# A change to a kernel

A Trainium2 kernel in raw Bass. Each change is traced through the code before it is run; then its result is given, and at the end why.

## The inputs

From the reference program:

~~~python
D_MODEL = 2048
BATCH = 1
SEQ = 256
DEPTH = 1
CHUNK = 64
N_MIXERS = 2
EPS = 1e-6
GLA_HEADS = 4
GLA_KEY_WIDTH = D_MODEL // 2
GLA_VAL_WIDTH = D_MODEL
GLA_DK = GLA_KEY_WIDTH // GLA_HEADS
GLA_DV = GLA_VAL_WIDTH // GLA_HEADS
GLA_GATE_RANK = 16
GLA_GATE_TEMP = 16.0
GLA_IN_WIDTH = 2 * GLA_KEY_WIDTH + 2 * GLA_VAL_WIDTH + GLA_GATE_RANK
S5_WIDTH = D_MODEL // 2
S5_GROUP = 16
S5_GROUPS = S5_WIDTH // S5_GROUP
S5_STATE = 64
S5_DT_MIN = 1e-3
S5_DT_MAX = 1e-1
S5_EIG_CLIP = -1e-4
MLP_HIDDEN = 4 * D_MODEL
N_HEADS = 8
HEAD_DIM = 128
ATTN_W = N_HEADS * HEAD_DIM
MOBA_BLOCK = 256
MOBA_TOPK = 3
MOBA_QCHUNK = 64
N_BUCKETS = 32
MAX_DISTANCE = 128
LRU_W = D_MODEL // 2
LRU_BLOCKS = 8
LRU_BW = LRU_W // LRU_BLOCKS
LRU_CONV = 4
LRU_C = 8.0
SC_W = D_MODEL // 2
SC_CONV = 3
D_FF = 4 * D_MODEL
N_BRANCH = 3
IN_SPLITS = (ATTN_W, ATTN_W, ATTN_W, LRU_W, LRU_W, SC_W, SC_W, SC_W, N_BRANCH * D_MODEL)
N_IN = sum(IN_SPLITS)
_drawn_inputs = setup_inputs
def setup_inputs(seed=0):
    out = dict(first_inputs(seed))
    for name, value in second_inputs(seed + 1).items():
        if name != "x":
            out[name + "_2"] = value
    return out
def setup_inputs(seed=0):
    import zlib
    import numpy as np
    out = dict(_drawn_inputs(seed))
    spreads = {}
    factors = {'gla_o_norm': 5.062,
     'mlp_norm': 2.989,
     'norm_mix_g_2': 2.793,
     'gate_b_2': 8.0,
     'rel_table_2': 6.578,
     'lru_ba_2': 64.0,
     'lru_bx_2': 28.693,
     'norm_mlp_g_2': 11.793,
     'final_g_2': 7.798,
     'lru_conv_b_2': 7.747}
    for name, (base, spread) in spreads.items():
        noise = np.random.default_rng([zlib.crc32(name.encode()), seed]).standard_normal(out[name].shape)
        drawn = base * np.exp(spread * noise) if base else spread * noise
        out[name] = __import__('jax').numpy.asarray(drawn.astype(out[name].dtype))
    for name, factor in factors.items():
        out[name] = (out[name] * factor).astype(out[name].dtype)
    return out
~~~

## The kernel

This version passes the check below. Parts that the changes do not touch are left out, as marked.

~~~python
from contextlib import ExitStack, contextmanager
import numpy as np
import concourse.bass as bass
from concourse import mybir
F32 = mybir.dt.float32
F32R = mybir.dt.float32r
ALU = mybir.AluOpType
ACT = mybir.ActivationFunctionType
AX_X = mybir.AxisListType.X
P = 128
T = 256
TT = T // P
D = 2048
KT = D // P
NB = 256
UK = 4
SLOTS = 4
SPACE = 200
PAIRS = KT // 2
EPS = 1e-6
HEADS, DK, DV, CHUNK = 4, 256, 512, 64
NCH = T // CHUNK
KEYW, VALW, RANK, TEMP = 1024, 2048, 16, 16.0
HID = 4 * D
NCK = HID // D
AH, AD = 8, 128
NBUCKET, MAXDIST = 32, 128
LW, CONV, SCONV = 1024, 4, 3
LKT = LW // P
NEG = -1e30
BW = 3 * P
STREAM = [("gk", 4, 4), ("gv", 8, 4), ("gq", 4, 4), ("gr", 8, 4), ("go", 8, 4), ("m1", 64, 4),
# ... lines 33 to 40 left out
ROUNDS = _u // SLOTS
MIX_UNITS = (4, 2, 4, 2, 4, 2)
# ... lines 43 to 46 left out
ROWS = {}
# ... lines 48 to 53 left out
ROWS_A = _r
# ... lines 55 to 59 left out
ROWS_B = _r - P
CHUNK_PAIRS = [(0, 1), (0, 2), (0, 3), (1, 2), (1, 3), (2, 3)]
class Steps:
    def __init__(self, eng, sem):
        self.eng, self.sem, self.n, self.count = eng, sem, 0, 0
    def done(self, ins):
        ins.then_inc(self.sem, 1)
        self.n, self.count = self.n + 1, self.count + 1
        self.eng.wait_ge(self.sem, self.n)
    @contextmanager
    def loop(self, lo, hi, per):
        start, count = self.n, self.count
        with self.eng.Fori(lo, hi) as i:
            self.n = start + (i - lo) * per
            yield i
            assert self.count - count == per, (self.count - count, per)
        self.n, self.count = start + (hi - lo) * per, count + (hi - lo) * per
def bucket_rows():
    dist = (T - 1) - np.arange(BW)
    n = np.maximum(dist, 0)
    exact = NBUCKET // 2
    nf = np.maximum(n, 1).astype(np.float32)
    large = exact + (np.log(nf / np.float32(exact)) / np.float32(np.log(MAXDIST / exact))
                     * np.float32(NBUCKET - exact)).astype(np.int32)
    b = np.where(n < exact, n, np.minimum(large, NBUCKET - 1))
    b = np.where(dist < 0, NBUCKET, b)
    return (np.arange(NBUCKET + 1)[:, None] == b[None, :]).astype(np.float32)
def build(nc, a, out, scratch):
    ctx = ExitStack()
    top = [4352]
    def at(name, shape, dt=F32, offset=None):
        size = -(-int(np.prod(shape[1:])) * 4 // 32) * 32
        if offset is None:
            offset = top[0]
            top[0] += size
        return nc.alloc_sbuf_tensor_at(name, shape, dt, offset=offset)
    KB = 1024
    raw = at("raw", [P, SLOTS, UK, NB])
    HIGHS, LOWS = 16, SLOTS * UK * NB + 52
    wsp = at("wsp", [P, 2 * SLOTS * UK * NB + P], F32R)
    def w_part(k, slot):
        n = UK * NB
        start = HIGHS + k * LOWS + slot * n
        return wsp[:, start:start + n].rearrange("p (t n) -> p t n", t=UK)
    def both_parts(slot, t):
        row = (slot * UK + t) * NB
        return wsp[:, HIGHS:HIGHS + 2 * LOWS].rearrange("p (k n) -> p k n", k=2)[:, :, row:row + NB]
    xs = at("xs", [P, KT, 2, T], F32R)
    arena_h = top[0]
    hs = at("hs", [P, KT, 2, T], F32R)
    xres = at("xres", [P, KT, T])
    arena_z = top[0]
    mixs = at("mixs", [P, KT, 2, T], F32R)
# ... lines 113 to 146 left out
    xpad = at("xpad", [P, 2, T + CONV - 1])
    sq = at("sq", [P, 2, 2, T])
    ssq = at("ssq", [P, 2, 2, T])
    rstd = at("rstd", [P, T])
    rres = at("rres", [P, T])
    rtmp = at("rtmp", [P, T])
    rcol = at("rcol", [P, TT])
    xsum = at("xsum", [P, TT])
    xsquare = at("xsquare", [P, D], offset=arena_m)
    par = at("par", [P, 2 * P])
    stage = at("stage", [P, 2, P], offset=arena_g + 13 * KB)
    ident = at("ident", [P, P])
    ones = at("ones", [P, P])
    cst = at("cst", [P, 2])
    gmix = at("gmix", [P, KT])
    c8 = at("c8", [P, LKT])
    lam_t = at("lam_t", [P, 3, LKT])
    segm = at("segm", [P, LKT, T], offset=arena_g)
    dec = at("dec", [P, 6, LKT])
    btot = at("btot", [P, NCH, LKT])
    glow = at("glow", [P, T], F32R, offset=arena_g + 12 * KB)
    wgu = at("wgu", [P, KEYW], F32R, offset=arena_g + 8 * KB)
    wgu_raw = at("wgu_raw", [P, KEYW], offset=arena_g + 16 * KB)
    onehot = at("onehot", [NBUCKET + 1, BW], offset=arena_h + 30 * KB)
    table = at("table", [NBUCKET + 1, AH])
    amax = at("amax", [P, 2])
    asum = at("asum", [P, 2])
    ainv = at("ainv", [P, 2])
    assert top[0] <= 229344, top[0]
    def psum(name, shape):
        return ctx.enter_context(nc.psum_tensor(name, shape, F32))
    acc = psum("acc", [P, 2, 2, 2, T])
    flat = [psum(f"misc{i}", [P, 2 * T]) for i in range(4)]
    M = [m[:].rearrange("p (a b) -> p a b", a=2) for m in flat]
    def sem(name):
        return ctx.enter_context(nc.semaphore(name))
    raw_landed = [sem(f"raw_landed{i}") for i in range(SLOTS)]
    hi_done, lo_done, unit_used = sem("hi_done"), sem("lo_done"), sem("unit_used")
    corr_ready, main_read = sem("corr_ready"), sem("main_read")
    value_ready, hi_ready, split_done = sem("value_ready"), sem("hi_ready"), sem("split_done")
    f_in, f_out = sem("f_in"), sem("f_out")
    sq_ready, ssq_done, norm_mm = sem("sq_ready"), sem("ssq_done"), sem("norm_mm")
    std_done, rstd_done, ssq_clear = sem("std_done"), sem("rstd_done"), sem("ssq_clear")
    x_landed = [sem(f"x_landed{q}") for q in range(4)]
    par_landed, wg_landed, tab_landed = sem("par_landed"), sem("wg_landed"), sem("tab_landed")
    const_done, zero_done = sem("const_done"), sem("zero_done")
    gain_landed, par_mm, par_done, x_mm = sem("gain_landed"), sem("par_mm"), sem("par_done"), sem("x_mm")
    bias_mm, bias_copied, bias_out, skew_landed = (sem("bias_mm"), sem("bias_copied"),
                                                   sem("bias_out"), sem("skew_landed"))
    bias_free = sem("bias_free")
    wg_hi, wg_ready, glow_mm, glow_corr, glow_done = (sem("wg_hi"), sem("wg_ready"), sem("glow_mm"),
                                                      sem("glow_corr"), sem("glow_done"))
    wgu_clear, wgu_hi, wgu_ready = sem("wgu_clear"), sem("wgu_hi"), sem("wgu_ready")
    gate_mm, gate_abs, gate_min, gate_ln = (sem("gate_mm"), sem("gate_abs"), sem("gate_min"),
                                            sem("gate_ln"))
    rcol_mm = sem("rcol_mm")
    x_kept, diag_ready = sem("x_kept"), sem("diag_ready")
    suffix_done, suffix_exp, dec_diff, dec_done = (sem("suffix_done"), sem("suffix_exp"),
                                                   sem("dec_diff"), sem("dec_done"))
    kd_ready, sc_mm, sc_copied, o_mm, o_copied = (sem("kd_ready"), sem("sc_mm"), sem("sc_copied"),
                                                  sem("o_mm"), sem("o_copied"))
    osum_done, onorm_mm, ostd_done = sem("osum_done"), sem("onorm_mm"), sem("ostd_done")
    qk_mm, attn_max, attn_exp, attn_ready = (sem("qk_mm"), sem("attn_max"), sem("attn_exp"),
                                             sem("attn_ready"))
    at_mm, at_copied, pv_mm, ya_hi, ya_done = (sem("at_mm"), sem("at_copied"), sem("pv_mm"),
                                               sem("ya_hi"), sem("ya_done"))
    qkv_ready, xc_ready, wax_landed = sem("qkv_ready"), sem("xc_ready"), sem("wax_landed")
    ga_mm, gx_mm, ga_act, gx_act = sem("ga_mm"), sem("gx_mm"), sem("ga_act"), sem("gx_act")
    lru_v, lru_s, lru_done, lam_in, lam_out = (sem("lru_v"), sem("lru_s"), sem("lru_done"),
                                               sem("lam_in"), sem("lam_out"))
    y_mm, y_copied, y_scaled, out_done = sem("y_mm"), sem("y_copied"), sem("y_scaled"), sem("out_done")
    act_steps, dve_steps, pool_steps = sem("act_steps"), sem("dve_steps"), sem("pool_steps")
    def prm(name, j=0, n=1):
        r = ROWS[name][0] + j
        return par[:, bass.ds(r, n)] if not isinstance(r, int) else par[:, r:r + n]
    def bc(ap, n=2):
        return ap[:].unsqueeze(1).to_broadcast([P, n, T])
    def kt_of(t, k):
        return t[:, k] if isinstance(k, int) else t[:, bass.ds(k, 1)].squeeze(1)
    def pair(t, i):
        return t[:, bass.ds(2 * i, 2)] if not isinstance(i, int) else t[:, 2 * i:2 * i + 2]
    LAST = BLOCK0["m2"] + 63
    def mlp_walk(loop, name, up, down):
        b0, r0 = BLOCK0[name], ROUND0[name]
        def go(fn, c, p, **kw):
            half = 0 if fn is up else 8
            for g in range(2):
                i = 2 * p + g
                fn(c, i, b0 + 16 * c + half + i, r0 + 16 * c + half + i, g, **kw)
        go(up, 0, 0, first=True)
        with loop(1, 4, "up") as p:
            go(up, 0, p)
        with loop(0, 4, "down") as p:
            go(down, 0, p)
        with loop(1, NCK - 1, "chunk") as c:
            with loop(0, 4, "up") as p:
                go(up, c, p)
            with loop(0, 4, "down") as p:
                go(down, c, p)
        with loop(0, 4, "up") as p:
            go(up, NCK - 1, p)
        go(down, NCK - 1, 0, last=True)
        with loop(1, 3, "last") as p:
            go(down, NCK - 1, p, last=True)
        go(down, NCK - 1, 3, last=True)
    def straight_walk(names, fn):
        for name in names:
            n = next(k for s, k, _ in STREAM if s == name)
            for i in range(n):
                fn(name, i, BLOCK0[name] + i, ROUND0[name] + i, i % 2)
    def mix_walk(loop, fn):
        b0, r0 = BLOCK0["mix"], ROUND0["mix"]
        with loop(1, 5, "mix") as m:
            u = 0
            for s in range(2):
                for j, units in enumerate(MIX_UNITS):
                    g = (6 * s + j) % 2
                    fn(j, 2 * m + (s - 2), b0 + 12 * m + (6 * s + j - 12), r0 - 9 + 9 * m, u, units, g)
                    u += units
    def units_of(round_, first, n):
        return [(round_ + (first + k) // SLOTS, (first + k) % SLOTS) for k in range(n)]
    GLA_A = ["gk", "gv", "gq", "gr"]
# ... lines 269 to 276 left out
    def _(sp):
        def load(w, row, col, rnd, slot, free=False):
            src = w[bass.ds(row, UK * P), bass.ds(col, NB)].rearrange("(t p) n -> p t n", p=P)
            if not free and not (isinstance(rnd, int) and rnd == 0):
                sp.wait_ge(lo_done, SLOTS * (rnd - 1) + slot + 1)
            sp.dma_start(raw[:, slot], src).then_inc(raw_landed[slot], 16)
        def loop(lo, hi, _):
            return sp.Fori(lo, hi)
        def block_load(w, col, rnd):
            for u in range(4):
                load(w, UK * P * u, col, rnd, u)
        def parameters(names):
            for name in names:
                r, k = ROWS[name]
                sp.dma_start(stage[r % P:r % P + k, r // P], a[name].rearrange("(r p) -> r p", p=P)).then_inc(par_landed, 16)
# ... lines 292 to 304 left out
        def straight(name, i, b, rnd, g):
            if name == "gk" and i < 2:
                return
            w, col = w_cols[name]
            block_load(a[w], col + i * NB, rnd)
        straight_walk(GLA_A + ["go"], straight)
        def up(c, i, b, rnd, g, first=False):
            block_load(w_up[0], c * D + i * NB, rnd)
        def down(c, i, b, rnd, g, last=False):
            for u in range(4):
                load(w_up[1], c * D + UK * P * u, i * NB, rnd, u)
# ... lines 316 to 322 left out
        def straight2(name, i, b, rnd, g):
            w, col = w_cols[name]
            block_load(a[w], col + i * NB, rnd)
            if (name, i) == ("k", 0):
                sp.wait_ge(unit_used, SLOTS * ROUND0["q"])
                for k, g in enumerate(("lru_wa_2", "lru_wx_2")):
                    sp.dma_start(wax[:, k], a[g].rearrange("g p n -> p g n")).then_inc(wax_landed, 16)
        straight_walk(L2_A, straight2)
        def mix(j, n, b, rnd, first, units, g):
            slots = units_of(rnd, first, units)
            if j % 2 == 0:
                for k, (r, s) in enumerate(slots):
                    load(a["w_in_2"], UK * P * k, 8192 + (j // 2) * D + n * NB, r, s)
            else:
                w = a[("w_attn_o_2", "w_lru_o_2", "w_sc_o_2")[j // 2]]
                load(w, UK * P, n * NB, *slots[1])
                load(w, 0, n * NB, *slots[0], free=True)
# ... lines 340 to 350 left out
    def _(pool):
        own = Steps(pool, pool_steps)
        own.done(pool.memset(ident[:], 0.0))
        pool.affine_select(out=ident[:], in_=ident[:], compare_op=ALU.not_equal, fill=1.0, base=0,
                           pattern=[[-1, P]], channel_multiplier=1).then_inc(const_done, 1)
        pool.memset(ones[:], 1.0).then_inc(const_done, 1)
        pool.memset(cst[:, 0:1], EPS).then_inc(const_done, 1)
        pool.memset(cst[:, 1:2], 1.0).then_inc(const_done, 1)
        for norm in range(5):
            two = norm == 2
            if norm:
                pool.wait_ge(norm_mm, norm)
                own.done(pool.memset(ssq[:], 0.0))
                with pool.Fori(0, PAIRS) as i:
                    pool.wait_ge(sq_ready, 8 * (norm - 1) + i + 1)
                    if norm > 1:
                        pool.wait_ge(ssq_done, 8 * (norm - 1) + i)
                    else:
                        pool.wait_ge(ssq_done, i)
                    for k in range(1 + two):
# ... lines 371 to 386 left out
    def _(pe):
        def loop(lo, hi, _):
            return pe.Fori(lo, hi)
        BROKEN = {"gk": (1, 2, 3), "gv": (0, 1), "gq": (0, 2, 3), "gr": (0, 1, 2, 3), "k": (1,), "v": (0,), "xr": range(4),
                  "scc": range(4), "scx": range(4), "br": (0,)}
        def spacer(to):
            pe.matmul(to[:, 0:SPACE], xs[:, 0, 0, 0:P], xs[:, 0, 0, 0:SPACE], start=True, stop=True, skip_group_check=True)
        def gemm(b, units, g, x, ready, k0=0, tokens_out=False, mid=None, before=None, mid_unit=2, spaced=False):
            if not (isinstance(b, int) and b < 2):
                pe.wait_ge(main_read, b - 1)
            for u, (rnd, slot) in enumerate(units):
                if before:
                    before(u)
                pe.wait_ge(lo_done, SLOTS * rnd + slot + 1)
                for s, v in ready(u):
                    pe.wait_ge(s, v)
                for t in range(UK):
                    k = UK * u + t
                    start, stop = k == 0, (u == len(units) - 1 and t == UK - 1)
                    for j in range(2):
                        cols = slice(j * P, j * P + P)
                        if tokens_out:
                            pe.matmul(acc[:, g, j], x[:, k0 + k, 0, cols], both_parts(slot, t), start=start,
                                      stop=False, skip_group_check=True)
                            ins = pe.matmul(acc[:, g, j, 1], x[:, k0 + k, 1, cols], w_part(0, slot)[:, t],
                                            start=False, stop=stop, skip_group_check=True)
                        else:
                            pe.matmul(acc[:, g, j], w_part(0, slot)[:, t, cols], x[:, k0 + k], start=start,
                                      stop=False, skip_group_check=True)
                            ins = pe.matmul(acc[:, g, j, 1], w_part(1, slot)[:, t, cols], x[:, k0 + k, 0],
                                            start=False, stop=stop, skip_group_check=True)
                        if t == j == 0:
                            if spaced and u == 0:
                                spacer(acc[:, g, 1, 0])
                            if mid and u == mid_unit + 1:
                                spacer(flat[1])
                ins.then_inc(unit_used, 1)
                if mid and u == mid_unit:
                    mid()
        def norm(n, two=False):
            def run():
                pe.wait_ge(ssq_done, 8 * n)
                for s, v in {1: [(ostd_done, HEADS)], 2: [(std_done, 2)], 3: [(gx_act, 4)]}[n]:
                    pe.wait_ge(s, v)
                for k in range(1 + two):
                    for j in range(2):
                        ins = pe.matmul(M[0][:, k], ones[:], ssq[:, k, j], start=(j == 0), stop=(j == 1),
                                        skip_group_check=True)
                ins.then_inc(norm_mm, 1)
            return run
        def split_upto(base):
            return lambda u: [(split_done, base + 2 * (u + 1))]
        pe.wait_ge(const_done, 2)
        pe.wait_ge(gain_landed, 16)
        pe.transpose(M[3][:, 0, 0:KT], stage[0:KT, 0], ident[0:KT, 0:KT]).then_inc(par_mm, 1)
        def inputs(u):
            for i in ((0, 1, 2, 3, 4, 5), (6, 7), (), ())[u]:
                if i % 2 == 0:
                    pe.wait_ge(x_landed[i // 2], 16)
                if i == 3:
                    pe.wait_ge(par_done, 1)
                if i >= 4:
                    pe.wait_ge(split_done, i - 3)
                    if i % 2 == 0:
                        pe.wait_ge(x_kept, i // 2 - 1)
                for t in range(2):
                    for j in range(TT):
                        k = 2 * i + t
                        ins = pe.transpose(M[i % 4][:, t, j * P:(j + 1) * P], xtok[:, j, k * P:(k + 1) * P], ident[:])
                ins.then_inc(x_mm, 1)
        def first_norm():
            pe.wait_ge(diag_ready, 1)
            pe.wait_ge(x_kept, 4)
            pe.wait_ge(const_done, 2)
            for j in range(TT):
                ins = pe.matmul(M[0][:, 0, j * P:(j + 1) * P], ones[:], h[:, 0, j * P:(j + 1) * P], start=True, stop=True,
                                skip_group_check=True)
            ins.then_inc(norm_mm, 1)
            pe.wait_ge(par_landed, 16 * (len(ROWS) - 1))
            pe.wait_ge(split_done, PAIRS)
            pe.transpose(M[3][:, 0, 0:ROWS_A], stage[0:ROWS_A, 0], ident[0:ROWS_A, 0:ROWS_A])
            pe.transpose(M[3][:, 1, 0:ROWS_B], stage[0:ROWS_B, 1], ident[0:ROWS_B, 0:ROWS_B]).then_inc(par_mm, 1)
        def hooks(name, i):
            if (name, i) == ("gv", 0):
                pe.wait_ge(zero_done, 3)
                pe.wait_ge(tab_landed, 32)
                pe.wait_ge(gate_min, 2)
                pe.wait_ge(gate_abs, 2)
                pe.matmul(flat[3][0:AH, 0:BW], table[:], onehot[:], start=True, stop=True).then_inc(bias_mm, 1)
            if (name, i) == ("gk", 1):
                pe.wait_ge(wg_ready, 1)
                for k in range(KT):
                    ins = pe.matmul(M[1], wgs[:, k].rearrange("p a b -> p (a b)"), xs[:, k], start=(k == 0),
                                    stop=(k == KT - 1), skip_group_check=True)
                ins.then_inc(glow_mm, 1)
            if name == "gk" and i in (2, 3):
                pe.wait_ge(glow_done, 1)
                pe.wait_ge(wgu_ready, 1)
                pe.wait_ge(par_done, 2)
                if i == 3:
                    pe.wait_ge(gate_min, 1)
                    pe.wait_ge(gate_abs, 1)
                for f in range(4):
                    ft = 4 * (i - 2) + f
                    ins = pe.matmul(M[2 + f // 2][:, f % 2], wgu[:, ft * P:(ft + 1) * P], glow[:],
                                    start=True, stop=True, skip_group_check=True)
                ins.then_inc(gate_mm, 1)
            step = {"gq": i, "gr": 4 + i}.get(name, 99)
            if 1 <= step <= 4:
                hd = step - 1
                pe.wait_ge(kd_ready, hd + 1)
                if hd:
                    pe.wait_ge(sc_copied, hd)
                for cs in range(NCH):
                    rows = slice((cs % 2) * CHUNK, (cs % 2) * CHUNK + CHUNK)
                    for ct in range(cs, NCH):
                        for dt in range(2):
                            if ct == cs:
                                keys = kT[:, 2 * hd + dt, cs * CHUNK:(cs + 1) * CHUNK]
                            else:
                                keys = keys_dec[:, hd % 2, dt, CHUNK_PAIRS.index((cs, ct))]
                            ins = pe.matmul(M[1][rows, cs // 2, ct * CHUNK:(ct + 1) * CHUNK], keys,
                                            qT[:, 2 * hd + dt, ct * CHUNK:(ct + 1) * CHUNK],
                                            start=(dt == 0), stop=(dt == 1), skip_group_check=True)
                ins.then_inc(sc_mm, 1)
            if 2 <= step <= 5:
                hd = step - 2
                pe.wait_ge(sc_copied, hd + 1)
                pe.wait_ge(bias_copied, 1)
                if hd:
# ... lines 517 to 535 left out
        def straight(name, i, b, rnd, g):
            mid = first_norm if (name, i) == ("gk", 1) else None
            before = inputs if (name, i) == ("gk", 0) else None
            gemm(b, units_of(rnd, 0, 4), g, xs, split_upto(PAIR0["x1"]), tokens_out=(name == "gv"), mid=mid,
                 before=before, mid_unit=3, spaced=i in BROKEN.get(name, ()))
            hooks(name, i)
        straight_walk(GLA_A, straight)
        def out_proj(name, x, base):
            r0, b0 = ROUND0[name], BLOCK0[name]
            with pe.Fori(0, 4) as p:
                for g in range(2):
                    gemm(b0 + 2 * p + g, units_of(r0 + 2 * p + g, 0, 4), g, x, split_upto(base))
        out_proj("go", hs, PAIR0["gr"])
        def mlp(name, x_base, h_base, norm_no, final):
            def up(c, i, b, rnd, g, first=False):
                gemm(b, units_of(rnd, 0, 4), g, xs, split_upto(x_base),
                     mid=norm(norm_no) if first and g == 0 else None)
            def down(c, i, b, rnd, g, last=False):
                gemm(b, units_of(rnd, 0, 4), g, hs, split_upto(h_base + 8 * c), spaced=last and final and not (isinstance(i, int) and i < 2))
                if last and final:
                    y_transpose(i)
            mlp_walk(loop, name, up, down)
        def y_transpose(i):
            if isinstance(i, int) and i == 0:
                return
            pe.wait_ge(value_ready, FINAL0 - PAIRS + i)
            if not (isinstance(i, int) and i == 1):
                pe.wait_ge(y_copied, i - 1)
            for t in range(2):
                for j in range(TT):
                    ins = pe.transpose(M[1][:, j, t * P:(t + 1) * P], h[:, t, j * P:(j + 1) * P], ident[:])
            ins.then_inc(y_mm, 1)
        mlp("m1", PAIR0["xm1"], PAIR0["h1"], 1, False)
        def hooks2(name, i):
# ... lines 570 to 601 left out
            if 4 <= s < 12:
# ... lines 603 to 609 left out
                for j in range(2):
                    ins = pe.matmul(M[0][:, j], wax[:, kind, 2 * li + j], xc[:, 2 * li + j], start=True, stop=True,
                                    skip_group_check=True)
                ins.then_inc(gx_mm if kind else ga_mm, 1)
        def straight2(name, i, b, rnd, g):
            mid = norm(2, two=True) if (name, i) == ("q", 0) else None
            gemm(b, units_of(rnd, 0, 4), g, xs, split_upto(PAIR0["x2"]), tokens_out=(name == "v"), mid=mid,
                 spaced=i in BROKEN.get(name, ()))
            hooks2(name, i)
        straight_walk(L2_A, straight2)
        def mix(j, n, b, rnd, first, units, g):
            if j % 2 == 0:
                gemm(b, units_of(rnd, first, units), g, xs, lambda u: [])
            else:
                x, k0 = ((hs, 0), (hs, LKT), (ycs, 0))[j // 2]
                gemm(b, units_of(rnd, first, units), g, x,
                     lambda u: [(split_done, PAIR0["mix"])] + ([(ya_done, AH)] if j == 1 else []), k0=k0)
        mix_walk(loop, mix)
        out_proj("lo", mixs, PAIR0["mix"])
# ... lines 629 to 631 left out
        for j in range(TT):
            for k in range(2):
                ins = pe.matmul(M[0][:, 0, 2 * j:2 * j + 2], ssq[:, 0, k, j * P:(j + 1) * P], ones[:, 0:2], start=(k == 0),
                                stop=(k == 1), skip_group_check=True)
        ins.then_inc(norm_mm, 1)
    def look_ahead(rnd, first, n):
        return units_of(rnd + 1, first, n)
    def is_past_end(rnd):
        return isinstance(rnd, int) and rnd >= ROUNDS
    @block.scalar
    def _(act):
        own = Steps(act, act_steps)
        PER = {"up": 0, "down": 0, "chunk": 0, "last": 0, "mix": 0}
        def loop(lo, hi, kind):
            return own.loop(lo, hi, PER[kind])
        def split_hi(rnd, slot):
            if is_past_end(rnd):
                return
            act.wait_ge(raw_landed[slot], 16 * (rnd + 1))
            if not (isinstance(rnd, int) and rnd == 0):
                act.wait_ge(unit_used, SLOTS * (rnd - 1) + slot + 1)
            act.activation(w_part(0, slot), raw[:, slot], ACT.Copy).then_inc(hi_done, 1)
        def evac(b, rnd, first, n, g):
            ahead = look_ahead(rnd, first, n)
            for r, s in ahead[:-1]:
                split_hi(r, s)
            r, s = units_of(rnd, first, n)[-1]
            act.wait_ge(unit_used, SLOTS * r + s + 1)
            act.activation(corr[:, g], acc[:, g, :, 1], ACT.Copy).then_inc(corr_ready, 1)
            split_hi(*ahead[-1])
        def emit(pair_no, dst, i, src=h):
            act.wait_ge(value_ready, pair_no + 1 - PAIRS)
            act.activation(pair(dst, i)[:, :, 0], src[:], ACT.Copy).then_inc(hi_ready, 1)
        def squares(n, i, gain=None):
            if not (n == 1 and isinstance(i, int) and i == 0):
                act.wait_ge(ssq_done, 8 * (n - 1) + i)
            ins = act.activation(sq[:, 0], pair(xres, i), ACT.Square)
            if gain:
                for j in range(2):
                    ins = act.activation(sq[:, 1, j], kt_of(xres, 2 * i + j), ACT.Square, scale=prm(gain, 2 * i + j))
            ins.then_inc(sq_ready, 1)
        def function(no, func, biases=None):
            act.wait_ge(f_in, no + 1)
            if biases is None:
                act.activation(fo[:], z[:], func).then_inc(f_out, 1)
            else:
                for j in range(2):
                    ins = act.activation(fo[:, j], z[:, j], func, bias=biases[j])
                ins.then_inc(f_out, 1)
        def std(n):
            act.wait_ge(norm_mm, n + 1)
            act.activation(rtmp[:], M[0][:, 0], ACT.Sqrt, scale=1.0 / D, bias=cst[:, 0:1]).then_inc(std_done, 1)
            if n == 2:
                act.wait_ge(rstd_done, 3)
                act.activation(rtmp[:], rstd[:], ACT.Sqrt, scale=1.0 / D, bias=cst[:, 0:1]).then_inc(std_done, 1)
        act.dma_start(stage[0:KT, 0], a["gla_norm"].rearrange("(r p) -> r p", p=P)).then_inc(gain_landed, 16)
        act.wait_ge(par_done, 1)
        for i in range(PAIRS):
            act.wait_ge(x_mm, i + 1)
            for j in range(2):
                ins = act.activation(xs[:, 2 * i + j, 0], M[i % 4][:, j], ACT.Copy, scale=prm("gla_norm", 2 * i + j))
            if i % 2 == 1:
                ins = act.activation(xres[:, 2 * i:2 * i + 2], M[i % 4], ACT.Copy)
            ins.then_inc(hi_ready, 1)
            if i % 2 == 1:
                split_hi(0, i // 2)
        act.wait_ge(const_done, 4)
        def first_evac(g):
            def token_squares(j):
                for q in range(4):
                    act.wait_ge(x_landed[q], 16)
                own.done(act.activation(xsquare[:], xtok[:, j], ACT.Square, accum_out=xsum[:, j:j + 1]))
            split_hi(1, 0)
            split_hi(1, 1)
            token_squares(0)
            split_hi(1, 2)
            token_squares(1)
            split_hi(1, 3)
            act.activation(rcol[:], xsum[:], ACT.Sqrt, scale=1.0 / D, bias=cst[:, 0:1]).then_inc(std_done, 1)
            act.wait_ge(unit_used, SLOTS)
            act.activation(corr[:, g], acc[:, g, :, 1], ACT.Copy).then_inc(corr_ready, 1)
        def gla_hooks(name, i):
            if (name, i) == ("gv", 0):
                act.wait_ge(bias_mm, 1)
                act.activation(bias_rows[:], flat[3][0:AH, 0:BW], ACT.Copy).then_inc(bias_copied, 1)
            block = {"gv": i, "gq": 8 + i}.get(name, 0)
            if 1 <= block <= AH:
                hd = block - 1
                act.wait_ge(bias_copied, 1)
                act.dma_start(scratch[hd * P * BW:(hd + 1) * P * BW].rearrange("(h p n) -> h p n", h=1, p=P),
                              bias_rows[hd:hd + 1].unsqueeze(1).to_broadcast([1, P, BW])).then_inc(bias_out, 16)
            if (name, i) == ("gk", 0):
                act.wait_ge(wg_landed, 80)
                act.wait_ge(zero_done, 1)
                act.activation(wgs[:, :, 0:3, 0:RANK], wg_raw[:].unsqueeze(2).to_broadcast([P, KT, 3, RANK]),
                               ACT.Copy).then_inc(wg_hi, 1)
            if (name, i) == ("gk", 1):
                act.wait_ge(glow_mm, 1)
                act.activation(fo[:, 0], M[1][:, 1], ACT.Copy).then_inc(glow_corr, 1)
                act.activation(wgu[:], wgu_raw[:], ACT.Copy).then_inc(wgu_hi, 1)
                act.wait_ge(zero_done, 3)
                act.dma_start(table[0:NBUCKET], a["rel_table_2"]).then_inc(tab_landed, 16)
                act.dma_start(onehot[:], a["onehot"]).then_inc(tab_landed, 16)
            if name == "gk" and i in (2, 3):
                act.wait_ge(gate_mm, i - 1)
                for f in range(4):
                    ft = 4 * (i - 2) + f
                    ins = act.activation(lat[:, ft], M[2 + f // 2][:, f % 2], ACT.Abs, bias=prm("gla_b_gate", ft))
                ins.then_inc(gate_abs, 1)
            if (name, i) == ("gv", 4):
                own.done(act.activation(lam_t[:, 0], prm("lru_lambda_2", 0, LKT), ACT.Abs))
                act.activation(lam_t[:, 1], lam_t[:, 0], ACT.Exp, scale=-1.0).then_inc(lam_in, 1)
            if (name, i) == ("gv", 0):
                act.wait_ge(gate_abs, 2)
                own.done(act.activation(lat[:], lat[:], ACT.Exp, scale=-1.0))
                act.activation(lat[:], lat[:], ACT.Ln, bias=cst[:, 1:2]).then_inc(gate_ln, 1)
            if (name, i) == ("gv", 3):
                act.wait_ge(suffix_done, 1)
                act.activation(lat[:], lat[:], ACT.Exp, scale=1.0 / TEMP).then_inc(suffix_exp, 1)
                act.wait_ge(dec_diff, 1)
                act.activation(dec[:], dec[:], ACT.Exp, scale=1.0 / TEMP).then_inc(dec_done, 1)
            step = {"gq": i, "gr": 4 + i}.get(name, 99)
            if 1 <= step <= 4:
# ... lines 755 to 758 left out
                for rows, s, t0 in ((slice(0, 64), 0, 0), (slice(64, P), 0, 64), (slice(0, 64), 1, 128),
                                    (slice(64, P), 1, 192)):
                    ins = act.activation(scores_sb[rows, hd % 2, s, t0:T], M[1][rows, s, t0:T], ACT.Copy)
                ins.then_inc(sc_copied, 1)
            if 3 <= step <= 6:
                hd = step - 3
                act.wait_ge(onorm_mm, hd + 1)
                act.activation(rtmp[:], M[0][:, 0], ACT.Sqrt, scale=1.0 / DV, bias=cst[:, 0:1]).then_inc(ostd_done, 1)
            if 2 <= step <= 5:
                hd = step - 2
# ... lines 769 to 771 left out
                for k in range(2):
                    act.activation(osb[:, 4 * hd + 2 * k:4 * hd + 2 * k + 2], M[2 + k], ACT.Copy)
                    ins = act.activation(osq[:, 2 * k:2 * k + 2], M[2 + k], ACT.Square)
                ins.then_inc(o_copied, 1)
        def gla(name, i, b, rnd, g):
            if (name, i) == ("gk", 0):
                first_evac(g)
            else:
                evac(b, rnd, 0, 4, g)
            if name == "gr":
                function(FUN0["gr"] + i, ACT.Sigmoid)
                if i == 0:
                    act.wait_ge(bias_out, 16 * AH)
                emit(PAIR0["gr"] + i, hs, i)
            gla_hooks(name, i)
        straight_walk(GLA_A, gla)
        def out_proj(name, pairs0, norm_no):
            with own.loop(0, 4, 0) as p:
                for g in range(2):
                    i = 2 * p + g
                    evac(BLOCK0[name] + i, ROUND0[name] + i, 0, 4, g)
                    emit(pairs0 + i, xs, i)
                    squares(norm_no, i)
        out_proj("go", PAIR0["xm1"], 1)
        def mlp(name, h_base, norm_no, then):
            def up(c, i, b, rnd, g, first=False):
                evac(b, rnd, 0, 4, g)
                if first and g == 0:
                    std(norm_no)
                emit(h_base + 8 * c + i, hs, i, src=z)
            def down(c, i, b, rnd, g, last=False):
                evac(b, rnd, 0, 4, g)
                if last:
                    then(i)
            mlp_walk(loop, name, up, down)
        def to_second(i):
            emit(PAIR0["x2"] + i, xs, i)
            squares(2, i, gain="final_norm")
        mlp("m1", PAIR0["h1"], 1, to_second)
        def l2_hooks(name, i):
# ... lines 812 to 815 left out
            def weights():
                act.wait_ge(attn_max, s + 1)
                act.activation(attn[:, 0:P], attn[:, 0:P], ACT.Exp, bias=amax[:, 0:1], accum_out=asum[:, 0:1])
                act.activation(attn[:, P:BW], attn[:, P:BW], ACT.Exp, bias=amax[:, 1:2],
                               accum_out=asum[:, 1:2]).then_inc(attn_exp, 1)
            if 1 <= s <= AH:
                act.wait_ge(at_mm, s)
                if s > 1:
                    act.wait_ge(pv_mm, s - 1)
                act.activation(attnT[:], flat[2][:, 0:BW], ACT.Copy).then_inc(at_copied, 1)
            if 2 <= s <= AH + 1:
                act.wait_ge(pv_mm, s - 1)
                act.activation(hs[:, s - 2, 0], M[3][:, 0], ACT.Copy).then_inc(ya_hi, 1)
            if s < AH and not (s >= 4 and s % 2):
                weights()
# ... lines 831 to 860 left out
        def second(name, i, b, rnd, g):
            evac(b, rnd, 0, 4, g)
            if (name, i) == ("q", 0):
                std(2)
            if name == "br":
                function(FUN0["br"] + i, ACT.Gelu_apprx_tanh)
                emit(PAIR0["yb"] + i, hs, 4 + i)
            if name == "scb":
                emit(PAIR0["yc"] + i, ycs, i)
            l2_hooks(name, i)
        straight_walk(L2_A, second)
        def mix(j, n, b, rnd, first, units, g):
            evac(b, rnd, first, units, g)
            if j % 2 == 0:
                function(FUN0["gate"] + 3 * n + j // 2, ACT.Sigmoid,
                         [prm("gate_b_2", (j // 2) * KT + 2 * n + k) for k in range(2)])
            if j == 5:
                emit(PAIR0["mix"] + n, mixs, n)
        mix_walk(loop, mix)
        out_proj("lo", PAIR0["xm2"], 3)
        def y_copy(i):
            if isinstance(i, int) and i == 0:
                return
            act.wait_ge(y_mm, i)
            act.activation(ytok[:, :, bass.ds(NB * (i - 1), NB)], M[1], ACT.Copy).then_inc(y_copied, 1)
        def to_output(i):
            act.wait_ge(value_ready, FINAL0 + i + 1 - PAIRS)
            squares(4, i)
            y_copy(i)
        mlp("m2", PAIR0["h2"], 3, to_output)
        y_copy(PAIRS)
        act.wait_ge(norm_mm, 5)
        act.activation(rcol[:], M[0][:, 0, 0:4:2], ACT.Sqrt, scale=1.0 / D, bias=cst[:, 0:1]).then_inc(std_done, 1)
    @block.vector
    def _(dve):
        own = Steps(dve, dve_steps)
        UP, DOWN, LASTD, MIX = 2, 2, 2, 8
        PER = {"up": UP, "down": DOWN, "chunk": 4 * UP + 4 * DOWN, "last": LASTD, "mix": MIX}
        def loop(lo, hi, kind):
            return own.loop(lo, hi, PER[kind])
        def split_lo(rnd, slot):
            if is_past_end(rnd):
                return
            dve.wait_ge(hi_done, SLOTS * rnd + slot + 1)
            dve.tensor_tensor(w_part(1, slot), raw[:, slot], w_part(0, slot).bitcast(F32),
                              ALU.subtract).then_inc(lo_done, 1)
        def take(b, rnd, first, n, g, then=None):
            for r, s in look_ahead(rnd, first, n)[:-1]:
                split_lo(r, s)
            if then:
                then()
            dve.wait_ge(corr_ready, b + 1)
            dve.tensor_tensor(z[:], acc[:, g, :, 0], corr[:, g], ALU.add).then_inc(main_read, 1)
            dve.wait_ge(main_read, b + 1)
        def last_split(rnd, first, n):
            split_lo(*look_ahead(rnd, first, n)[-1])
        def emit(pair_no, dst, i, src=h):
            dve.wait_ge(hi_ready, pair_no + 1)
            dve.tensor_tensor(pair(dst, i)[:, :, 1], src[:], pair(dst, i)[:, :, 0].bitcast(F32),
                              ALU.subtract).then_inc(split_done, 1)
            dve.wait_ge(split_done, pair_no + 1)
        def gained(i, gain):
            for j in range(2):
                g = gmix[:, bass.ds(2 * i + j, 1)] if gain == "gmix" else prm(gain, 2 * i + j)
                ins = dve.tensor_scalar(h[:, j], kt_of(xres, 2 * i + j), g, None, ALU.mult)
            ins.then_inc(value_ready, 1)
        def scaled(dst, factor=1.0):
            return dve.scalar_tensor_tensor(out=dst, in0=z[:], scalar=factor, in1=bc(rstd), op0=ALU.mult, op1=ALU.mult)
        dve.wait_ge(par_mm, 1)
        dve.tensor_copy(par[:, 0:KT], M[3][:, 0, 0:KT]).then_inc(par_done, 1)
        dve.wait_ge(par_done, 1)
        for i in range(PAIRS):
            dve.wait_ge(hi_ready, i + 1)
            for j in range(2):
                ins = dve.scalar_tensor_tensor(out=xs[:, 2 * i + j, 1], in0=M[i % 4][:, j], scalar=prm("gla_norm", 2 * i + j),
                                               in1=xs[:, 2 * i + j, 0].bitcast(F32), op0=ALU.mult, op1=ALU.subtract)
            ins.then_inc(split_done, 1)
            if i % 2 == 0:
                dve.tensor_copy(xres[:, 2 * i:2 * i + 2], M[i % 4]).then_inc(x_kept, 1)
            else:
                split_lo(0, i // 2)
        def first_take(g):
            for u in range(4):
                split_lo(1, u)
            dve.wait_ge(std_done, 1)
            own.done(dve.reciprocal(rcol[:], rcol[:]))
            dve.wait_ge(const_done, 1)
            for j in range(TT):
                ins = dve.tensor_scalar(h[:, 0, j * P:(j + 1) * P], ident[:], rcol[:, j:j + 1], None, ALU.mult)
            ins.then_inc(diag_ready, 1)
            dve.wait_ge(corr_ready, 1)
            dve.tensor_tensor(z[:], acc[:, g, :, 0], corr[:, g], ALU.add).then_inc(main_read, 1)
            dve.wait_ge(main_read, 1)
        def first_keys():
            dve.wait_ge(norm_mm, 1)
            dve.tensor_copy(rstd[:], M[0][:, 0]).then_inc(rstd_done, 1)
            dve.wait_ge(rstd_done, 1)
            own.done(scaled(kT[:, 0:2]))
            parameters()
        def parameters():
            dve.wait_ge(par_mm, 2)
            dve.tensor_copy(par[:, KT:ROWS_A], M[3][:, 0, KT:ROWS_A])
            dve.tensor_copy(par[:, P:P + ROWS_B], M[3][:, 1, 0:ROWS_B]).then_inc(par_done, 1)
            dve.wait_ge(par_done, 2)
            dve.tensor_scalar(prm("lru_bx_2", 0, LKT), prm("lru_bx_2", 0, LKT), 0.5, None, ALU.mult)
            dve.tensor_tensor(gmix[:], prm("final_norm", 0, KT), prm("norm_mix_g_2", 0, KT), ALU.mult)
            own.done(dve.tensor_scalar(lam_t[:, 2], prm("lru_lambda_2", 0, LKT), -1.0, 0.0, ALU.mult, ALU.max))
        def softplus():
            dve.wait_ge(lam_in, 1)
            e, s1, s2 = lam_t[:, 1], lam_t[:, 0], c8[:]
            own.done(dve.tensor_scalar(s1, e, 2.0, None, ALU.add))
            own.done(dve.reciprocal(s1, s1))
            own.done(dve.tensor_tensor(s1, s1, e, ALU.mult))
            own.done(dve.tensor_tensor(s2, s1, s1, ALU.mult))
            own.done(dve.tensor_scalar(e, s2, 1.0 / 15, 1.0 / 13, ALU.mult, ALU.add))
            for k in (11, 9, 7, 5, 3, 1):
                own.done(dve.tensor_tensor(e, e, s2, ALU.mult))
                own.done(dve.tensor_scalar(e, e, 1.0 / k, None, ALU.add))
            own.done(dve.tensor_tensor(e, e, s1, ALU.mult))
            own.done(dve.scalar_tensor_tensor(out=e, in0=e, scalar=2.0, in1=lam_t[:, 2], op0=ALU.mult, op1=ALU.add))
            dve.tensor_scalar(c8[:], e, -8.0, None, ALU.mult).then_inc(lam_out, 1)
        def gla_hooks(name, i):
            if (name, i) == ("gv", 5):
                softplus()
            if (name, i) == ("gk", 0):
                dve.wait_ge(wg_hi, 1)
                dve.tensor_tensor(wgs[:, :, 3, 0:RANK], wg_raw[:], wgs[:, :, 0, 0:RANK].bitcast(F32),
                                  ALU.subtract).then_inc(wg_ready, 1)
            if (name, i) == ("gk", 1):
                dve.wait_ge(glow_corr, 1)
                own.done(dve.tensor_tensor(fo[:, 1], M[1][:, 0], fo[:, 0], ALU.add))
                own.done(dve.tensor_tensor(fo[:, 1], fo[:, 1], rstd[:], ALU.mult))
                own.done(dve.tensor_copy(glow[:], fo[:, 1]))
                low = slice(32, 32 + RANK)
                dve.tensor_tensor(glow[low], fo[low, 1], glow[low].bitcast(F32), ALU.subtract).then_inc(glow_done, 1)
                low = slice(64, 64 + RANK)
                dve.wait_ge(wgu_hi, 1)
# ... lines 998 to 1044 left out
        def inv_rms(std_no):
            dve.wait_ge(std_done, std_no)
            dve.reciprocal(rstd[:], rtmp[:]).then_inc(rstd_done, 1)
            dve.wait_ge(rstd_done, std_no)
        def gla(name, i, b, rnd, g):
            if (name, i) == ("gk", 0):
                first_take(g)
                gla_hooks(name, i)
                return
            take(b, rnd, 0, 4, g, first_keys if (name, i) == ("gk", 1) else None)
            if name == "gk":
                own.done(scaled(kT[:, 2 * i:2 * i + 2]))
# ... lines 1057 to 1077 left out
        def add_residual(i):
            own.done(dve.tensor_tensor(pair(xres, i), pair(xres, i), z[:], ALU.add))
        def out_proj(name, pairs0, gain):
            with own.loop(0, 4, 2) as p:
                for g in range(2):
                    i = 2 * p + g
                    take(BLOCK0[name] + i, ROUND0[name] + i, 0, 4, g)
                    add_residual(i)
                    gained(i, gain)
                    last_split(ROUND0[name] + i, 0, 4)
                    emit(pairs0 + i, xs, i)
        out_proj("go", PAIR0["xm1"], "mlp_norm")
        def mlp(name, h_base, std_no, gain, pairs0):
            def up(c, i, b, rnd, g, first=False):
                take(b, rnd, 0, 4, g)
                if first and g == 0:
                    inv_rms(std_no)
                own.done(scaled(h[:]))
                dve.scalar_tensor_tensor(out=z[:], in0=h[:], scalar=0.0, in1=h[:], op0=ALU.max,
                                         op1=ALU.mult).then_inc(value_ready, 1)
                last_split(rnd, 0, 4)
                emit(h_base + 8 * c + i, hs, i, src=z)
            def down(c, i, b, rnd, g, last=False):
                take(b, rnd, 0, 4, g)
                add_residual(i)
                if last:
                    if pairs0 == FINAL0 and not (isinstance(i, int) and i == 0):
                        dve.wait_ge(y_mm, i)
                    gained(i, gain)
                last_split(rnd, 0, 4)
                if last and pairs0 != FINAL0:
                    emit(pairs0 + i, xs, i)
            mlp_walk(loop, name, up, down)
        mlp("m1", PAIR0["h1"], 2, "gmix", PAIR0["x2"])
        def l2_hooks(name, i):
            if name == "q":
                for kt in range(4 * i, 4 * i + 4):
                    ins = dve.scalar_tensor_tensor(out=xres[:, kt], in0=xres[:, kt], scalar=prm("final_norm", kt), in1=rres[:],
                                                   op0=ALU.mult, op1=ALU.mult)
                own.done(ins)
# ... lines 1118 to 1121 left out
            if s < AH:
                dve.wait_ge(qk_mm, s + 1)
                if s == 0:
                    dve.wait_ge(skew_landed, 16 * AH)
                else:
                    dve.wait_ge(at_mm, s)
                dve.scalar_tensor_tensor(out=attn[:, 0:P], in0=flat[1][:, 0:P], scalar=AD ** -0.5, in1=skew[:, s, P:T],
# ... lines 1129 to 1158 left out
        def conv(dst, j, width, weight, shift, bias=None):
            for k in range(width):
                src = xpad[:, j, shift + k:shift + k + T]
                if k == 0:
                    w = prm(weight[0], weight[1])
                    if bias is not None:
                        ins = dve.tensor_scalar(dst, src, w, bias, ALU.mult, ALU.add)
                    else:
                        ins = dve.tensor_scalar(dst, src, w, None, ALU.mult)
                else:
                    ins = dve.scalar_tensor_tensor(out=dst, in0=src, scalar=prm(weight[0], weight[1] + k * LKT), in1=dst,
                                                   op0=ALU.mult, op1=ALU.add)
# ... lines 1171 to 1173 left out
        def second(name, i, b, rnd, g):
# ... lines 1175 to 1184 left out
            if name in ("q", "k"):
                scaled(pair(q2 if name == "q" else k2, i)).then_inc(qkv_ready, 1)
                dve.wait_ge(qkv_ready, i + 1 + (4 if name == "k" else 0))
            if name == "v":
                if i == 0:
# ... lines 1190 to 1227 left out
        def mix(j, n, b, rnd, first, units, g):
# ... lines 1229 to 1234 left out
            elif branch == 0:
                own.done(dve.tensor_tensor(h[:], z[:], fo[:], ALU.mult))
            else:
                own.done(dve.tensor_tensor(z[:], z[:], fo[:], ALU.mult))
                ins = dve.tensor_tensor(h[:], h[:], z[:], ALU.add)
                if branch == 2:
                    ins.then_inc(value_ready, 1)
                else:
                    own.done(ins)
            last_split(rnd, first, units)
# ... lines 1245 to 1257 left out
NAMES = ["x", "gla_norm", "gla_w_in", "gla_w_gate_up", "gla_b_gate", "gla_o_norm", "gla_w_out", "mlp_norm",
# ... lines 1259 to 1261 left out
def kernel(**inputs):
# ... lines 1263 to 1277 left out
    for name, v in arrays.items():
        aps[name[3:]] = nc.dram_tensor(name, v.shape, mybir.dt.from_np(v.dtype), kind="ExternalInput").ap()
    out = nc.dram_tensor("out_dram", (T, D), F32, kind="ExternalOutput").ap()
    scratch = nc.dram_tensor("bias_scratch", (AH * P * BW,), F32, kind="Internal").ap()
# ... lines 1282 to 1286 left out
~~~

## The check

Each version is built for the chip and then run in the instruction-level simulator with its race detector on. The run must end, and the outputs must be finite and agree with the reference within bounds. A version can fail by a data race, a semaphore race, a deadlock, NaN or inf, wrong values, a read of memory that it has not written, or a refusal by the build. The simulator fills memory that was never written with NaN and refuses most reads of bytes that still belong to an earlier tile. The race detector takes semaphore waits and drains, with what follows from them, as order. Queue order serves between TensorE's matmuls and transposes, except in the row-tile case below; on another engine it does not order a compute instruction's write after an earlier compute instruction's read, whatever the distance. It also counts as data races, when nothing orders them, two engines on one PSUM bank and 32-partition quadrant, reads included; two matmuls from different row tiles of one tiling mode into one bank and quadrant; and two Pool instructions in which different Q7 cores both read or both write the same 16 partitions, the cores being counted from each operand's start partition. A wait on an engine's compute instruction covers its earlier compute instructions. Most reads of SBUF or PSUM bytes last written under another tensor's name are refused, padding included.

## Change 1, to the kernel above

~~~diff
--- before.py
+++ after.py
@@ -200,7 +200,7 @@
     gate_mm, gate_abs, gate_min, gate_ln = (sem("gate_mm"), sem("gate_abs"), sem("gate_min"),
                                             sem("gate_ln"))
     rcol_mm = sem("rcol_mm")
-    x_kept, diag_ready = sem("x_kept"), sem("diag_ready")
+    x_kept, x_kept_act, diag_ready = sem("x_kept"), sem("x_kept_act"), sem("diag_ready")
     suffix_done, suffix_exp, dec_diff, dec_done = (sem("suffix_done"), sem("suffix_exp"),
                                                    sem("dec_diff"), sem("dec_done"))
     kd_ready, sc_mm, sc_copied, o_mm, o_copied = (sem("kd_ready"), sem("sc_mm"), sem("sc_copied"),
@@ -449,6 +449,8 @@
                     pe.wait_ge(split_done, i - 3)
                     if i % 2 == 0:
                         pe.wait_ge(x_kept, i // 2 - 1)
+                    else:
+                        pe.wait_ge(x_kept_act, (i - 3) // 2)
                 for t in range(2):
                     for j in range(TT):
                         k = 2 * i + t
@@ -457,6 +459,7 @@
         def first_norm():
             pe.wait_ge(diag_ready, 1)
             pe.wait_ge(x_kept, 4)
+            pe.wait_ge(x_kept_act, 4)
             pe.wait_ge(const_done, 2)
             for j in range(TT):
                 ins = pe.matmul(M[0][:, 0, j * P:(j + 1) * P], ones[:], h[:, 0, j * P:(j + 1) * P], start=True, stop=True,
@@ -685,17 +688,18 @@
                 act.wait_ge(rstd_done, 3)
                 act.activation(rtmp[:], rstd[:], ACT.Sqrt, scale=1.0 / D, bias=cst[:, 0:1]).then_inc(std_done, 1)
         act.dma_start(stage[0:KT, 0], a["gla_norm"].rearrange("(r p) -> r p", p=P)).then_inc(gain_landed, 16)
+        act.wait_ge(const_done, 4)
+        act.activation(xsum[:, 0:1], cst[:, 0:1], ACT.Copy)
         act.wait_ge(par_done, 1)
         for i in range(PAIRS):
             act.wait_ge(x_mm, i + 1)
             for j in range(2):
                 ins = act.activation(xs[:, 2 * i + j, 0], M[i % 4][:, j], ACT.Copy, scale=prm("gla_norm", 2 * i + j))
-            if i % 2 == 1:
-                ins = act.activation(xres[:, 2 * i:2 * i + 2], M[i % 4], ACT.Copy)
             ins.then_inc(hi_ready, 1)
-            if i % 2 == 1:
+            if i % 2 == 0:
                 split_hi(0, i // 2)
-        act.wait_ge(const_done, 4)
+            else:
+                act.activation(xres[:, 2 * i:2 * i + 2], M[i % 4], ACT.Copy).then_inc(x_kept_act, 1)
         def first_evac(g):
             def token_squares(j):
                 for q in range(4):
@@ -936,9 +940,9 @@
                                                in1=xs[:, 2 * i + j, 0].bitcast(F32), op0=ALU.mult, op1=ALU.subtract)
             ins.then_inc(split_done, 1)
             if i % 2 == 0:
-                dve.tensor_copy(xres[:, 2 * i:2 * i + 2], M[i % 4]).then_inc(x_kept, 1)
+                split_lo(0, i // 2)
             else:
-                split_lo(0, i // 2)
+                dve.tensor_copy(xres[:, 2 * i - 2:2 * i], M[(i - 1) % 4]).then_inc(x_kept, 1)
         def first_take(g):
             for u in range(4):
                 split_lo(1, u)
~~~

### Trace

1. The diff, hunk by hunk.
- Hunk 1: adds the semaphore `x_kept_act`.
- Hunk 2 (TensorE, `inputs`): for odd i >= 4, adds `pe.wait_ge(x_kept_act, (i - 3) // 2)` before the transposes into `M[i % 4]`.
- Hunk 3 (TensorE, `first_norm`): adds `pe.wait_ge(x_kept_act, 4)` before the matmuls into `M[0]`.
- Hunk 4 (ScalarE): moves `act.wait_ge(const_done, 4)` to the top and adds a Copy of `cst[:, 0:1]` into `xsum[:, 0:1]`. `hi_ready` now sits on the second `xs` activation for every i. `split_hi(0, i // 2)` moves to even i. The odd `xres` copy out of `M[i % 4]` follows the `hi_ready` increment and raises `x_kept_act`.
- Hunk 5 (VectorE): `split_lo(0, i // 2)` moves to even i. The copy of the even pair, `M[(i - 1) % 4]` into `xres[:, 2i-2:2i]`, moves to odd i and raises `x_kept`.

2. Banks. Each `M[n]` views `flat[n]`, shape `[P, 2 * T]` fp32: 512 × 4 = 2048 bytes per partition, one bank on all 128 partitions, so all four quadrants. Trip i uses bank `M[i % 4]`: i = 1, 5 use `M[1]`, i = 3, 7 use `M[3]`.

3. Hunk 4, the moved wait and the new Copy. `const_done` is raised four times by Pool, and the last two increments are the `cst` memsets. A wait for 4 needs all four, so `cst[:, 0:1]` is written under its own name before the read. Pool reaches those memsets after only its own step wait, so the earlier wait cannot stall for ever. Both operands are fp32 `[128, 1]` in SBUF, legal for ScalarE. The later `std_done` activation that uses `cst` as bias stays behind the same wait in ScalarE's stream.

4. Neighbours of the new Copy. The next writer of `xsum[:, 0:1]` is `token_squares(0)` through `accum_out`, on the same engine. Is that write ordered after the Copy? The Copy carries no increment. The check says a wait on an engine's compute instruction covers its earlier compute instructions. In trip 4 ScalarE waits `x_mm >= 5`; those transposes follow `pe.wait_ge(split_done, 1)`; that increment follows `dve.wait_ge(hi_ready, 1)`; and `hi_ready` 1 comes from a ScalarE activation issued after the Copy. The chain runs back to ScalarE and closes the question.

5. Hunks 4 and 5, odd trips, who touches `M[i % 4]`. Before the change, for odd i, `ins` was reassigned to the `xres` copy, so `hi_ready` rose only after ScalarE's last read of the bank, and VectorE's `dve.wait_ge(hi_ready, i + 1)` kept the two engines apart. After it, trip i = 1 runs as follows.
- ScalarE: `act.wait_ge(x_mm, 2)`; two activations read `M[1][:, 0]` and `M[1][:, 1]`; the second raises `hi_ready` to 2; next comes `act.activation(xres[:, 2:4], M[1], ACT.Copy).then_inc(x_kept_act, 1)`, with no wait in between.
- VectorE: `dve.wait_ge(hi_ready, 2)`; then two `scalar_tensor_tensor` with `in0=M[1][:, j]`.
Does anything order VectorE's two reads against ScalarE's whole-bank read? VectorE's wait covers the instruction that raised `hi_ready` and earlier ones, and the copy comes later. VectorE never waits on `x_kept_act`; only TensorE does. In the other direction ScalarE does not wait on `split_done` in this loop. VectorE's waits before trip 1 are `hi_ready` 1 and `hi_done` 1, both from earlier ScalarE instructions. Both engines are released by the same event and read bank `M[1]`, all quadrants, unordered. The Trainium skill, "PSUM — Partial Sum Buffer", states that a ScalarE read together with a VectorE read on one bank and quadrant raises a collision, same bytes or not, and the check counts it as a data race, reads included.

6. The same pair in later trips. i = 3: `hi_ready` 4, bank `M[3]`, `xres[:, 6:8]`. i = 5: `hi_ready` 6, bank `M[1]`. i = 7: `hi_ready` 8, bank `M[3]`, `xres[:, 14:16]`. All four odd trips carry the conflict; i = 1 is the earliest.

7. Even trips and the delayed VectorE copy. At i = 0 ScalarE reads `M[0]` twice, raises `hi_ready` to 1 and goes to `split_hi(0, 0)`, which touches SBUF only. VectorE reads `M[0]` after that wait. At i = 1 VectorE copies `M[0]` into `xres[:, 0:2]`. ScalarE's next read of `M[0]` is trip 4, behind `x_mm >= 5`, itself behind `pe.wait_ge(x_kept, 1)`, the increment of that very copy. At i = 7 the copy takes `M[6 % 4] = M[2]` into `xres[:, 12:14]`. Even pairs 0, 2, 4, 6 come from VectorE and odd pairs from ScalarE, so all 16 `xres` tiles are written. This part holds.

8. Hunk 2, bank reuse by TensorE.
- i = 4 into `M[0]`: `split_done >= 1`, `x_kept >= 1` (copy of pair 0).
- i = 5 into `M[1]`: `split_done >= 2`, `x_kept_act >= 1` (ScalarE copy of pair 1).
- i = 6 into `M[2]`: `split_done >= 3`, `x_kept >= 2` (copy at VectorE trip 3).
- i = 7 into `M[3]`: `split_done >= 4`, `x_kept_act >= 2` (pair 3).
Each overwrite follows every reader of the old contents. `x_kept` is raised by VectorE alone and `x_kept_act` by ScalarE alone, so each value names one instruction.

9. Can the new order deadlock? `inputs(0)` issues i = 0 to 5; its waits need VectorE trip 1 and ScalarE trip 1, which need `x_mm >= 2` and `raw_landed[0]`, neither behind TensorE's later work in the printed lines. Unit u = 0 then needs `lo_done >= 1` (VectorE trip 0) and `split_done >= 2`. `inputs(1)` needs trip 3 on both engines, which needs `x_mm >= 4` and `raw_landed[1]`. Units 2 and 3 need `lo_done` 3 and 4, now raised at trips 4 and 6, earlier than before. `hi_done` and `lo_done` still count slots 0 to 3 in order, four each. The first loads on the sync queue (lines 292 to 304) are left out. The printed waits form no cycle.

10. Hunk 3. Both counters end at 4 (i = 1, 3, 5, 7). `first_norm` writes `M[0]` after `x_kept >= 4` and `M[3]` after `x_kept_act >= 4` and `split_done >= 8`, so ScalarE's last copy out of `M[3]`, no longer under `hi_ready`, is covered by the added wait. The `M[1]` matmuls in `hooks` at ("gk", 1) come after `first_norm` on TensorE and inherit it. Later VectorE uses of the odd `xres` pairs follow `norm_mm >= 1` in `first_keys`, which carries the same order.

11. Weighing. The new semaphore guards TensorE's reuse of the banks correctly, the counts are reached, and the operands are legal. One fault remains: in every odd trip ScalarE's `xres` copy and VectorE's `scalar_tensor_tensor` read one PSUM bank with no wait between them. The missing order does not depend on the schedule, and it is first met at i = 1 on `M[1]`, at the start of the kernel. The forecast is that the race detector stops the run there with a PSUM bank conflict.

Verdict before the run: it fails with a data race (chance of passing: 4 in 100).

### Result

The version failed with a data race.

~~~text
PsumBankConflict: PSUM bank conflict (core 0): DVE READ(misc1) and the earlier Activation READ(misc1) both use PSUM bank 5, partitions 0-31, and nothing orders them: the earlier instruction is Activation instruction #8 and engine DVE is only synchronized with Activation instructions through #7.
Prior Instruction I-11182 : ACT Activation out=[dt.float32@xres_53_set+512:[[4096, 128], [1, 512]]] in=[dt.float32@misc1_set:[[512, 128], [1, 512]], 0, 1, 0] func=ActivationFunctionType.Copy  update:S[x_kept_act]++1
Current Instruction I-14334 : DVE TensorScalarPtr wait:S[hi_ready]>=2 out=[dt.float32r@xs_51_set+1280:[[8192, 128], [1, 256]]] in=[dt.float32@misc1_set:[[512, 128], [1, 256]], dt.float32@par_95_set+2:[[256, 128], [1, 1]], dt.float32@xs_51_set+1024:[[8192, 128], [1, 256]]] op0=AluOpType.mult reverse0=False op1=AluOpType.subtract reverse1=False apply_transpose=False is_tensor_scalar_addr=False is_scalar_tensor_tensor=True is_tensor_tensor_scan=False negate_second_output=False 
Prior Instruction Traceback:
  File 
~~~

## Trying a fix

Steps 5 and 6 of the trace found this fault. The prior `ACT` instruction is the trip 1 `xres` copy raising `x_kept_act`; the current `DVE` one waits only for `hi_ready` >= 2, hence "through #7" against instruction #8. `misc1` is `M[1]`. The traceback is cut.

~~~diff
--- before.py
+++ after.py
@@ -700,4 +700,5 @@
                 split_hi(0, i // 2)
             else:
+                act.wait_ge(split_done, i + 1)
                 act.activation(xres[:, 2 * i:2 * i + 2], M[i % 4], ACT.Copy).then_inc(x_kept_act, 1)
         def first_evac(g):
~~~

`split_done` reaches i + 1 after both VectorE reads of `M[i % 4]`, so ScalarE's copy follows them in all four odd trips. VectorE needs only `hi_ready` i + 1 and earlier `hi_done` counts, all raised before the new wait, so no cycle forms. VectorE's next copy reads the other bank `M[(i - 1) % 4]`. The uncounted `split_done` increments follow later `hi_ready` ones. What remains is a hidden fault in left-out lines. Chance of passing: 92 in 100.

The patched version passed the check.

The run confirms that `act.wait_ge(split_done, i + 1)` lets the version pass the check; no chip ran it. It cures the fault: ScalarE's odd copy follows VectorE's two reads of that bank. The overlap of those reads is given up; the early `hi_ready` stays. A VectorE wait on `x_kept_act` would also serve. "needs only `hi_ready` i + 1 and earlier `hi_done` counts" omits `par_mm` 1 and `par_done` 1, both met before the loop.

## Why change 1 failed

The rule is in the Trainium skill, "PSUM — Partial Sum Buffer", and the check applies it: two engines may not use one bank and quadrant unordered, reads included. In the original kernel the odd `xres` copy itself carried the `hi_ready` increment, so VectorE waited for it. A chip would be harmed wherever the reads overlap: the same page reports status 1004 and wrong data for colliding readers (not run for this kernel).

The trace in hindsight. Steps 5 and 6 decided it, and their finding holds: step 5 placed the `xres` copy behind the `hi_ready` increment, and step 6 extended that to the other odd trips, of which the message shows none. One sentence of step 5 is false: its list of VectorE's waits before trip 1 omits `par_mm` 1 and `par_done` 1. Neither orders the copy. Step 9 rested on the left-out first loads of the sync queue. The patched version keeps the `xsum` Copy, the moved `const_done` wait, the even-trip splits and the TensorE waits of hunks 2 and 3. Its pass supports steps 3, 4, 8 and 9 in the simulator, though no run tested a hunk alone.

To carry over. When a change moves a semaphore increment from an engine's last access to a PSUM bank to an earlier instruction, check every other engine released by that increment that touches the same bank and quadrant, readers as well as writers.
